# A change to a kernel

A Trainium2 kernel in Tile. Each change is traced through the code before it is run; then its result is given, and at the end why.

## The inputs

From the reference program:

~~~python
D_MODEL = 2048
BATCH = 1
SEQ = 256
DEPTH = 4
N_MIXERS = 3
RMS_EPS = 1e-6
RWKV_HEAD_DIM = 64
RWKV_HEADS = D_MODEL // RWKV_HEAD_DIM
DECAY_LORA = 96
AAA_LORA = 96
MV_LORA = 64
RWKV_LN_EPS = 64e-5
ATT_HEAD_DIM = 128
DILATED_CONFIG = ((128, 1), (512, 4), (2048, 16))
ATT_GROUPS = len(DILATED_CONFIG)
ATT_HEADS_PER_GROUP = D_MODEL // (2 * ATT_HEAD_DIM)
ATT_BRANCH = ATT_HEADS_PER_GROUP * ATT_HEAD_DIM
ATT_QKV = 3 * ATT_GROUPS * ATT_BRANCH
ATT_BLOCK = 128
ROPE_THETA = 500000.0
ROPE_DIM = ATT_HEAD_DIM // 4
POOL_WINDOWS = (2, 4, 8, 16)
POOL_WIDTH = D_MODEL
POOL_GROUP = POOL_WIDTH // len(POOL_WINDOWS)
kernel_name = "hybrid_rwkv7_dilated_attn_pool_trunk"
~~~

The reference program's inputs, by name, type and shape:

~~~text
x: float32 [1, 256, 2048]
positions: int32 [1, 256]
norm_w: float32 [4, 2048]
a_mu: float32 [2, 6, 2048]
a_w_in: float32 [2, 4, 2048, 2048]
a_w0: float32 [2, 2048]
a_w1: float32 [2, 2048, 96]
a_w2: float32 [2, 96, 2048]
a_a0: float32 [2, 2048]
a_a1: float32 [2, 2048, 96]
a_a2: float32 [2, 96, 2048]
a_k_k: float32 [2, 2048]
a_k_a: float32 [2, 2048]
a_r_k: float32 [2, 32, 64]
a_lnx_w: float32 [2, 2048]
a_lnx_b: float32 [2, 2048]
a_v0: float32 [1, 2048]
a_v1: float32 [1, 2048, 64]
a_v2: float32 [1, 64, 2048]
a_w_out: float32 [2, 2048, 2048]
b_w_in: float32 [1, 2048, 10240]
b_qn_w: float32 [1, 3, 128]
b_kn_w: float32 [1, 3, 128]
b_w_out: float32 [1, 1024, 2048]
c_w_in: float32 [1, 2048, 4096]
c_w_grp: float32 [1, 4, 512, 512]
c_scale: float32 [1, 2048]
c_w_out: float32 [1, 2048, 2048]
~~~

## The kernel

This version passes the check below. Parts that the changes do not touch are left out, as marked.

~~~python
import math
from contextlib import ExitStack
import numpy as np
import concourse.bass as bass
import concourse.tile as tile
from concourse import mybir
F32 = mybir.dt.float32
F32R = mybir.dt.float32r
I32 = mybir.dt.int32
AF = mybir.ActivationFunctionType
ALU = mybir.AluOpType
P = 128
D = 2048
S = 256
KT = D // P
NB = 256
RMS_EPS = 1e-6
LN_EPS = 64e-5
C = 64
NC_ = S // C
PRIO_D = 100
HLB = 3
QNB = 512
QHEADS = QNB // 128
# ... lines 25 to 30 left out
GROUPS = 3
DILATIONS = (1, 4, 16)
WINDOWS = (128, 512, 2048)
HEAD = 128
AHEADS = 8
BRANCH = AHEADS * HEAD
ROPE_HALF = 16
POOL_WIN = (2, 4, 8, 16)
VECS = (
# ... lines 40 to 44 left out
VIX = {v: i for i, v in enumerate(VECS)}
# ... lines 46 to 48 left out
for _n, _w in (("ident", 128), ("bd", 128), ("cent", 128), ("smask", 128),
               ("eye16", 256), ("scan", 256), ("rows", 4),
# ... lines 51 to 55 left out
def shape_constants():
# ... lines 57 to 61 left out
    put("ident", np.eye(P))
    blk = (p[:, None] // 64 == p[None, :] // 64).astype(np.float32)
    put("bd", blk)
    put("cent", np.eye(P) - blk / 64.0)
    put("rows", np.stack([p % 32 < 16, p % 32 >= 16, p % 64 < 32, p % 64 >= 32], 1))
# ... lines 67 to 69 left out
    put("eye16", np.broadcast_to(np.eye(16).reshape(1, 256), (P, 256)))
    put("scan", np.broadcast_to((np.arange(S) % C != 0)[None], (P, S)))
    inv = 500000.0 ** (-np.arange(0, 2 * ROPE_HALF, 2, dtype=np.float64) / (2 * ROPE_HALF))
    rc = np.stack([1.0 / np.minimum(np.arange(16) + 1, w) for w in POOL_WIN])
    put("rcnt", np.broadcast_to(rc.reshape(1, -1), (P, 64)))
# ... lines 75 to 77 left out
    for g, (w, d) in enumerate(zip(WINDOWS, DILATIONS)):
        for tt, off, n in ((0, g * 128, 128), (1, 3 * 128 + g * 256, 256)):
            dist = (tt * 128 + q) - k[:, :n]
            ok = (dist >= 0) & (dist <= w) & (dist % d == 0)
            c2[:, off:off + n] = np.where(ok, 0.0, -1e30)
    return c1, c2, np.ascontiguousarray(np.broadcast_to(inv[None], (P, ROPE_HALF)), np.float32)
class Trunk:
    def __init__(self, tc, ins, out, ctx, layers=(0, 1, 2, 3)):
        self.tc, self.nc, self.i, self.out, self.ctx = tc, tc.nc, ins, out, ctx
        self.layers = layers
        self.queue, self.active, self.pre, self.now = [], [], [], 0.0
        nc = self.nc
        pool = lambda name, bufs=1, **k: ctx.enter_context(tc.tile_pool(name=name, bufs=bufs, **k))
        self.cp = pool("cst")
        self.wp = pool("wts")
        self.xp = pool("mix")
        self.mp = pool("small")
        self.ps = pool("psm", space=bass.MemoryType.PSUM)
        self.dp = pool("drm", space=bass.MemoryType.DRAM)
        self.H = None
        self.hid = None
        self.load = 0.0
        self.xd = [self.dp.tile([KT // 2, P, 2, S], F32, name=f"xd{i}") for i in range(3)]
        self.rd = self.dp.tile([KT // 2, P, 2, S], F32, name="rd")
        self.vd = [self.dp.tile([KT // 2, P, 2, S], F32, name=f"vd{i}") for i in range(2)]
        self.yd = self.dp.tile([KT // 2, P, 2, S], F32, name="yd")
        self.zd = [self.dp.tile([KT // 2, P, 2, S], F32, name=f"zd{i}") for i in range(2)]
# ... lines 105 to 113 stand in the diff
        nc.vector.memset(self.ones, 1.0)
        self.eps = self.cp.tile([P, 5], F32, name="eps")
        nc.vector.memset(self.eps[:, 0:1], RMS_EPS)
        nc.vector.memset(self.eps[:, 1:2], LN_EPS)
        nc.vector.memset(self.eps[:, 2:3], 0.5 * LN_SHIFT * math.log(2.0))
        nc.vector.memset(self.eps[:, 3:4], -ZMIN)
        nc.vector.memset(self.eps[:, 4:5], 1e-24 * 2.0 ** LN_SHIFT)
        self.neg24 = self.cp.tile([P, 1], F32, name="neg24")
        nc.vector.memset(self.neg24, -1e-24)
        c1 = self.cp.tile([P, C1W], F32, name="c1")
        nc.sync.dma_start(c1, self.i["c1"])
        self.c1 = c1
# ... lines 126 to 135 stand in the diff
            nc.vector.tensor_scalar(self.omka[:, l * KT:(l + 1) * KT], self.prm[:, o:o + KT],
                                    -1.0, 1.0, op0=ALU.mult, op1=ALU.add)
        self.zb = self.cp.tile([P, 5 * KT], F32, name="zb")
        for q, key in enumerate((("w0", 0), ("a0", 0), ("w0", 1), ("a0", 1), ("v0",))):
            o = ix[key] * KT
            nc.vector.tensor_scalar_add(self.zb[:, q * KT:(q + 1) * KT], self.prm[:, o:o + KT],
                                        -ZMIN)
        self.zbix = {("w0", 0): 0, ("a0", 0): 1, ("w0", 1): 2, ("a0", 1): 3, ("v0",): 4}
    def cst(self, name):
        o, w = C1[name]
        return self.c1[:, o:o + w]
    def col(self, key, j):
        o = VIX[key] * KT + j
        return self.prm[:, o:o + 1]
    def split(self, src):
# ... lines 151 to 153 left out
        nc.scalar.copy(hi, src)
# ... lines 155 to 158 left out
        made = {}
        def xs(k):
            if k // 2 not in made:
                made[k // 2] = make(k // 2 * 2)
            hi, lo = made[k // 2]
            return hi[:, k % 2], lo[:, k % 2]
        return xs
# ... lines 166 to 172 stand in the diff
        nc.scalar.copy(whi, raw)
        nc.vector.tensor_tensor(wlo, raw, whi.bitcast(F32), op=ALU.subtract)
        return whi, wlo
    def tick(self, us):
        self.now += us
        self.load = max(0.0, self.load - us * self.RATE)
        slack = 0.0
        while True:
            if self.queue and self.queue[0][1]() and all(o[1] != "A" for o in self.active):
                self.active.append([self.queue.pop(0)[0], "A", None, self.now])
# ... lines 183 to 185 left out
            due = [it for it in self.active if it[2] is None and it[3] <= self.now + slack]
            due = [it for it in due if self.load < (self.CAPC if it[1] == "C" else self.CAP)]
# ... lines 188 to 190 left out
            it = min(due, key=lambda o: (o[1] != "C", o[3]))
# ... lines 192 to 212 left out
    def linear(self, wv, n_lo, n_hi, xs, consume, kt=KT, rounds=0, wide=False, then=None):
        nc = self.nc
        blocks = list(range(n_lo, n_hi, NB))
        ch, use = [], []
        while blocks:
            cols = blocks[:2 if wide and not use else 1]
            blocks = blocks[len(cols):]
            ch += [(wv, kc, c) for kc in range(kt // 4) for c in cols]
            use += [(cols, kc, not blocks) for kc in range(kt // 4)]
        got, self.pre = self.pre, []
        assert len(got) <= len(ch)
        done = 0
        if then:
            ch += [(then[0], kc, then[1]) for kc in range(self.AHEAD)]
        own = sum(len(c) for c, _, _ in use)
        pss = None
        for n, (cols, kc, final) in enumerate(use):
# ... lines 230 to 236 left out
            for k4 in range(4):
# ... lines 238 to 245 left out
                for ps, (whi, wlo) in zip(pss, ws):
                    for m in range(2):
# ... lines 248 to 250 left out
                        for q, (a, b) in enumerate(prod):
                            nc.tensor.matmul(ps[:, m], a, b,
                                             start=(k == 0 and m == 0 and q == 0),
                                             stop=(k == kt - 1 and q == 2),
                                             skip_group_check=True)
# ... lines 256 to 260 left out
    def linear_tokens(self, wv, blocks, xs, consume, then):
        nc = self.nc
        kper, nb = wv.shape[-2:]
        ch = [(wv, kc, c) for c in blocks for kc in range(KT // kper)]
# ... lines 265 to 286 left out
    def sigmoid(self, out, z, bias=None, scale=1.0):
        nc = self.nc
        nc.scalar.activation(out, z, AF.Relu, scale=scale,
                             bias=self.eps[:out.shape[0], 3:4] if bias is None else bias)
        self.sigmoid_tail(out)
    def square(self, x, first, last, direct=False):
        nc, sp = self.nc, self.sp
        if first:
            self.acc = None
            self.ss = self.ps.tile([P, S], F32, tag="sm", name="ss", bufs=2) if direct else None
            self.ssn = 0
            self.even = False
        sq = sp.tile([P, 2, S], F32, tag="sq", name="sq", bufs=8 if direct else 2)
# ... lines 300 to 304 left out
        def add(t, stop):
            for q in range(2):
                nc.tensor.matmul(self.ss, self.ones, t[:, q], start=self.ssn == 0,
                                 stop=stop and q == 1)
                self.ssn += 1
# ... lines 310 to 315 left out
            self.ss = self.ps.tile([P, S], F32, tag="sm", name="ss", bufs=2)
# ... lines 317 to 324 left out
    def token_scales(self):
        nc = self.nc
        self.rs = self.tp.tile([P, S], F32, tag="rs", name="rs", bufs=1)
        nc.scalar.activation(self.rs, self.ss, AF.Ln, scale=1.0 / D, bias=self.eps[:, 0:1])
        nc.scalar.activation(self.rs, self.rs, AF.Exp, scale=-0.5)
        sc = self.ps.tile([P, 2, 2], F32, tag="sm", name="ssc", bufs=2)
        for tt in range(2):
# ... lines 332 to 343 left out
        nc.scalar.activation(rs, self.ss, AF.Ln, scale=1.0 / D, bias=self.eps[:, 0:1])
        nc.scalar.activation(rs, rs, AF.Exp, scale=-0.5)
# ... lines 346 to 360 left out
            x = self.mp.tile([P, 2, S], F32, tag="io", name="xx", bufs=4)
# ... lines 362 to 370 left out
        self.hid_pool = self.hid.enter_context(self.phase("hid"))
    def stored(self, li):
        def load(k):
            t = self.mp.tile([P, 2, S], F32, tag="io", name="zl", bufs=4)
# ... lines 375 to 377 left out
    def out_proj(self, wv, xs, kt, li):
        nc = self.nc
        last = li == len(self.layers) - 1
        layer = None if last else self.layers[li + 1]
        late = not last and layer % 3 != 0
        xt, xs2 = [], {}
        src = self.i["xT"] if li == 0 else self.xd[li - 1]
        def consume(j, ps):
            xo = self.mp.tile([P, 2, S], F32, tag="io", name="xo", bufs=4)
            nc.sync.dma_start(xo, src[j // 2])
            xn = (self.sp if last or late else self.hid_pool).tile([P, 2, S], F32, tag="xn", name="xn", bufs=KT // 2)
            nc.vector.tensor_tensor(xn, xo, ps, op=ALU.add)
            nc.sync.dma_start((self.out if last else self.xd[li])[j // 2], xn)
            xt.append(xn)
            if not last:
                self.square(xn, j == 0, j == KT - 2)
        def ahead(k):
# ... lines 395 to 398 left out
            for q in range(2):
                w = self.col(("norm", layer), k // 2 * 2 + q)
                nc.scalar.activation(hi[:, q], xt[k // 2][:, q], AF.Copy, scale=w)
# ... lines 402 to 409 left out
        if late:
            w2 = self.i["b_qkv" if layer % 3 == 1 else "c_w_in"][0]
            then = (w2, 0, whole, True)
        self.linear(wv, 0, D, xs, consume, kt=kt, then=then)
# ... lines 414 to 421 left out
    def mix(self, l, m, k):
        nc = self.nc
        t = self.rp.tile([P, 2, S], F32, tag="mt", name="mt", bufs=2)
        if self.H is not None:
            self.hmake(k)
        else:
            h = []
            for q in range(2):
                h.append(self.rp.tile([P, 2, S], F32, tag="hl", name="hl", bufs=HLB))
                nc.sync.dma_start(h[q], self.hd[k // 2, :, q])
        for q in range(2):
            mu = self.col(("mu", l, m), k + q)
            if self.H is None:
# ... lines 435 to 441 stand in the diff
                                               op0=ALU.mult, op1=ALU.add)
        return t
    def mixer_inputs(self, l, m):
        def make(k):
            if self.H is None:
                return self.split(self.mix(l, m, k))
            with self.tc.manual_schedule(engines={mybir.EngineType.DVE}):
# ... lines 449 to 454 left out
    def lora_in(self, l, n, pool, w2, srcs):
# ... lines 456 to 459 left out
        w2[n] = a[w2n][li_]
        wt = pool.tile([P, KT, rank], F32, tag="l1", name="l1", bufs=2)
        nc.scalar.dma_start(wt, a[w1n][li_])
        u = self.ps.tile([P, 2, rank], F32, tag="sm", name="u", bufs=2)
        for k in range(0, KT, 2):
            x = self.mix(l, m, k)
            for q in range(2):
                for tt in range(2):
                    nc.tensor.matmul(u[:, tt], x[:, q, tt * P:(tt + 1) * P], wt[:, k + q],
                                     start=(k + q + tt == 0), stop=(k + q == KT - 1),
                                     skip_group_check=True)
            yield 0.7, 0.4
        t = self.rp.tile([P, 2, rank], F32, tag="mt", name="lt", bufs=2)
        if n == "w":
            self.sigmoid(t, u, scale=2.0)
            nc.vector.tensor_scalar(t, t, 2.0, -1.0, op0=ALU.mult, op1=ALU.add)
        else:
            nc.scalar.copy(t, u)
        yield 0.0, 3.0
        tp = self.ps.tile([P, S], F32, tag="sm", name="ltp", bufs=2)
        for tt in range(2):
            nc.tensor.transpose(tp[:rank, tt * P:(tt + 1) * P], t[:, tt], self.cst("ident"))
        r = self.rp.tile([rank, S], F32, tag="ls" + n, name="ls" + n, bufs=1)
        nc.scalar.copy(r, tp[:rank])
        srcs[n] = r
    def lora_out(self, out, w2, j, src, rank, key):
        nc = self.nc
        wt = self.rp.tile([rank, 2 * P], F32, tag="l2", name="l2", bufs=2)
        nc.scalar.dma_start(wt, w2[:, j * P:(j + 2) * P])
        z = self.ps.tile([P, 2, S], F32, tag="sm", name="z", bufs=2)
        for q in range(2):
            nc.tensor.matmul(z[:, q], wt[:, q * P:(q + 1) * P], src, start=True, stop=True)
        for q in range(2):
            o = self.zbix[key] * KT + j + q
            nc.scalar.activation(out[:, q], z[:, q], AF.Relu, bias=self.zb[:, o:o + 1])
    def sigmoid_tail(self, t):
        nc = self.nc
        nc.scalar.activation(t, t, AF.Exp, scale=-1.0, bias=self.eps[:t.shape[0], 3:4])
        nc.scalar.activation(t, t, AF.Ln, bias=1.0)
        nc.scalar.activation(t, t, AF.Exp, scale=-1.0)
    def drain(self):
        while self.queue or self.active:
            self.tick(0.5)
    def rwkv(self, l, li):
# ... lines 504 to 509 stand in the diff
            def take(j, ps):
                t = io("rvo")
                nc.scalar.copy(t, ps)
                nc.scalar.dma_start(dst[j // 2], t)
                have[m].add(j)
            return take
        take_r, take_k = keep(self.rd, 0), keep(self.kd, 1)
        def take_v(j, ps):
            t = io("rvo")
            if l == 0:
                nc.scalar.copy(t, ps)
            else:
                sg = io("sgv")
                self.lora_out(sg, w2["v"], j, srcs["v"], LORA_V, ("v0",))
                self.sigmoid_tail(sg)
                nc.sync.dma_start(t, self.vd[0][j // 2])
                nc.vector.tensor_tensor(t, t, ps, op=ALU.subtract)
                nc.vector.tensor_tensor(t, t, sg, op=ALU.mult)
                nc.vector.tensor_tensor(t, t, ps, op=ALU.add)
            nc.scalar.dma_start(self.vd[l][j // 2], t)
            def turn():
                vps = self.ps.tile([P, 2, 2, 2, C], F32, tag="ch", name="vps", bufs=2)
                for tt in range(2):
                    for q in range(2):
                        nc.tensor.matmul(vps[:, tt, :, q], t[:, q, tt * P:(tt + 1) * P],
# ... lines 535 to 542 stand in the diff
        def take_g(j, ps):
            s = io("gs")
            self.sigmoid(s, ps)
            nc.vector.tensor_tensor(s, s, ps, op=ALU.mult)
            have[3].add(j)
            if j in have[4]:
                y = io("yl")
                nc.sync.dma_start(y, self.yd[j // 2])
                nc.vector.tensor_tensor(y, y, s, op=ALU.mult)
                nc.sync.dma_start(self.zd[li % 2][j // 2], y)
                have[5].add(j)
            else:
                nc.scalar.dma_start(self.gd[j // 2], s)
        zs = self.stored(li)
        with self.phase(f"lora{l}") as lp:
            xs = self.mixer_inputs(l, 0)
            self.linear(win(0), 0, 2 * NB, xs, take_r, wide=True)
            self.queue += [(self.lora_in(l, n, lp, w2, srcs), lambda: True)
                           for n in (("w", "a") if l == 0 else ("w", "a", "v"))]
            self.queue.append((self.spill(), lambda: True))
            m, lo = self.order[0][:2]
            then = (win(m), lo, self.mixer_inputs(l, m), False)
            self.part(win(0), 2 * NB, D, xs, take_r, 1 if l == 0 else 2, then)
            self.drain()
        self.H = None
# ... lines 568 to 575 stand in the diff
                if n + 1 < len(self.order):
                    m2, lo2 = self.order[n + 1][:2]
                    then = (win(m2), lo2, self.mixer_inputs(l, m2), False)
                else:
                    then = (a["a_w_out"][l], 0,
                            lambda k: zs(k) if k // 2 * 2 in have[5] else None, True)
# ... lines 582 to 602 stand in the diff
        Wi = T("Wi", [P, 2, S], 1)
        for q in range(2):
            nc.vector.tensor_tensor_scan(Wi[:, q], self.cst("scan"), sg[:, q], 0.0,
                                         op0=ALU.mult, op1=ALU.add)
        W = T("W", [P, 2, NC_, C + 1], 1)
        nc.vector.memset(W[:, :, :, 0:1], 1.0)
        nc.scalar.activation(W[:, :, :, 1:], c3(Wi), AF.Exp, scale=-DECAY)
        nc.scalar.activation(Wi, Wi, AF.Exp, scale=DECAY)
        Wc = T("Wc", [P, 2, NC_], FLY)
        nc.vector.tensor_copy(Wc, W[:, :, :, C])
        kk = T("kk", [P, 2, S], 1)
        for q in range(2):
            nc.scalar.activation(kk[:, q], kt[:, q], AF.Square, scale=self.col(("k_k", l), j + q))
        yield 0.0, 5.0
        ssp = self.ps.tile([P, 2, S], F32, tag="sm", name="ssp", bufs=2)
        nc.tensor.matmul(ssp.rearrange("p q t -> p (q t)"), self.cst("bd"),
                         kk.rearrange("p q t -> p (q t)"), start=True, stop=True)
        nrm = sg[:, 0:2]
        nc.scalar.activation(nrm, ssp, AF.Relu, bias=self.neg24)
# ... lines 622 to 656 stand in the diff
                                     start=True, stop=True)
# ... lines 658 to 671 stand in the diff
            tps = self.ps.tile([P, NC_, P], F32, tag="sm", name="tps", bufs=2)
            for c in range(NC_):
                nc.tensor.transpose(tps[:, c], BK[:, q, c].rearrange("p b t -> p (b t)"),
# ... lines 675 to 830 stand in the diff
        self.cos = pool.tile([P, 2, ROPE_HALF], F32, name="cos")
        self.sin = pool.tile([P, 2, ROPE_HALF], F32, name="sin")
        with self.tc.tile_pool(name="rope", bufs=1) as tp:
            pi = tp.tile([P, 2], I32, name="pi")
            nc.scalar.dma_start(pi, self.i["pos"])
            invf = tp.tile([P, ROPE_HALF], F32, name="invf")
# ... lines 837 to 840 left out
            for tt in range(2):
                nc.vector.tensor_scalar_mul(ang[:, tt], invf, pf[:, tt:tt + 1])
            k = tp.tile([P, 2, ROPE_HALF], F32, name="k")
            big = 1.5 * 2.0 ** 23
            nc.vector.tensor_scalar(k, ang, 1.0 / (2 * math.pi), big, op0=ALU.mult, op1=ALU.add)
            nc.vector.tensor_scalar_add(k, k, -big)
            rest = 2 * math.pi
            for bits in (4, 12, 20, None):
                if bits is None:
# ... lines 850 to 853 left out
                nc.vector.scalar_tensor_tensor(ang, k, -part, ang, op0=ALU.mult, op1=ALU.add)
# ... lines 855 to 858 left out
            nc.vector.tensor_tensor(cosa, cosa, k, op=ALU.add)
# ... lines 860 to 865 left out
    def attention(self, li):
        nc, sp, tc = self.nc, self.sp, self.tc
        T = lambda tag, shape, bufs: sp.tile(shape, F32, tag=tag, name=tag, bufs=bufs)
# ... lines 869 to 876 left out
        for u in range(6):
            for q, (half, tr) in enumerate(((0, self.cos), (1, self.sin),
                                            (0, self.sin), (1, self.cos))):
                w = qkr[:, u, half * ROPE_HALF:(half + 1) * ROPE_HALF]
                nc.vector.tensor_tensor(tab[:, u, q], tr,
                                        w.unsqueeze(1).broadcast_to([P, 2, ROPE_HALF]),
# ... lines 883 to 894 left out
        heads = [2] * (AHEADS // 2)
# ... lines 896 to 900 left out
        def take(i, pss):
# ... lines 902 to 907 left out
            if part == 2:
                for tt in range(2):
                    for n, t in enumerate(tiles):
                        nc.scalar.activation(t[:, tt], pss[tt][:, n * S:(n + 1) * S], AF.Copy,
                                             scale=self.rsc[:, 0, tt:tt + 1])
# ... lines 913 to 921 left out
                    tp = self.ps.tile([P, 2, S], F32, tag="sm", name="tp", bufs=2)
# ... lines 923 to 933 left out
            t, s = (self.mp.tile([P, 2, S], F32, tag="io", name=n, bufs=4) for n in ("gt", "gs"))
# ... lines 935 to 939 left out
            z = self.mp.tile([P, 2, S], F32, tag="io", name="zg", bufs=4)
# ... lines 941 to 949 left out
    def qk_heads(self, part, g, pss, tab):
        nc, sp = self.nc, self.sp
        T = lambda tag, shape, bufs: sp.tile(shape, F32, tag=tag, name=tag, bufs=bufs)
# ... lines 953 to 955 left out
        for tt in range(2):
            sq = T("sq4", [P, QHEADS, HEAD], 2)
# ... lines 958 to 962 left out
        nc.scalar.activation(ss, ss, AF.Exp, scale=-0.5)
        qs = T("qs", [P, 2, QHEADS, HEAD], 2)
        for tt in range(2):
# ... lines 966 to 976 left out
    def attend(self, hd, ho, qkv, mask, oT):
        nc, sp = self.nc, self.sp
        T = lambda tag, shape, bufs: sp.tile(shape, F32, tag=tag, name=tag, bufs=bufs)
        qT, kT, vt = qkv
        scs = []
        for tt in range(2):
            n = P * (tt + 1)
            sc = T("sc", [P, GROUPS * S], 3)
# ... lines 985 to 988 left out
                sp_ = self.ps.tile([P, 512], F32, tag="sm", name="scp", bufs=2)
# ... lines 990 to 999 left out
            st = T("st", [P, 4], 3)
# ... lines 1001 to 1008 left out
        op = self.ps.tile([P, S], F32, tag="ch", name="op", bufs=2)
        for tt in range(2):
            sc, nb = scs[tt], GROUPS * (tt + 1)
# ... lines 1012 to 1014 left out
                tp = self.ps.tile([P, 4, P], F32, tag="sm", name="ptp", bufs=2)
                for b in range(b0, b1):
                    nc.tensor.transpose(tp[:, b - b0], sc[:, b * P:(b + 1) * P], self.cst("ident"))
# ... lines 1018 to 1020 left out
            for b in range(nb):
                g, kb = divmod(b, tt + 1)
# ... lines 1023 to 1027 left out
    def pooling(self, li):
        nc, sp = self.nc, self.sp
        T = lambda tag, shape, bufs: sp.tile(shape, F32, tag=tag, name=tag, bufs=bufs)
# ... lines 1031 to 1063 left out
        for g in range(4):
# ... lines 1065 to 1080 left out
            self.linear(wg, 0, 512, lambda k, g=g: (dhi[:, g * 4 + k], dlo[:, g * 4 + k]),
                        take_y, kt=4)
    def run(self):
# ... lines 1084 to 1098 left out
        for li, layer in enumerate(self.layers):
            kind = layer % 3
            kt = KT
# ... lines 1102 to 1106 left out
            else:
# ... lines 1108 to 1110 left out
                with self.phase(f"l{li}") as self.sp:
                    if kind == 1:
                        zs = self.attention(li)
                        wo, kt = self.i["b_w_out"][0], BRANCH // P
# ... lines 1115 to 1130 left out
_TOKENS = ["b_qkv"]
_PLAIN = ["a_w2", "a_a2", "a_v2"]
def host_layout(inputs):
# ... lines 1134 to 1137 left out
    for n in _BLOCKS + _TOKENS:
        w = g[n]
        nb, k = (QNB, 2) if n in _TOKENS else (NB, 4)
# ... lines 1141 to 1152 left out
    rows = []
# ... lines 1154 to 1186 left out
~~~

## The check

Each version is built for the chip and then run in the instruction-level simulator with its race detector on. The run must end, and the outputs must be finite and agree with the reference within bounds. A version can fail by a data race, a semaphore race, a deadlock, NaN or inf, wrong values, a read of memory that it has not written, or a refusal by the build. The simulator fills memory that was never written with NaN and refuses most reads of bytes that still belong to an earlier tile. Tile gives a tile its slot at its first write; tiles of one tag take their slots in the order in which the code first writes them, while other ready work may be reordered; a deadlock over slots is found when the kernel is built.

## Change 1, to the kernel above

~~~diff
--- before.py
+++ after.py
@@ -105,9 +105,10 @@
         self.hd = self.dp.tile([KT // 2, P, 2, 2, S], F32, name="hd")
         self.kd = self.dp.tile([KT // 2, P, 2, S], F32, name="kd")
         self.gd = self.dp.tile([KT // 2, P, 2, S], F32, name="gd")
-        self.vcd = self.dp.tile([KT // 2, S, 2 * P], F32, name="vcd")
-        self.ntd = [self.dp.tile([C, 2, 8, C], F32, name=f"ntd{i}") for i in range(2)]
-        self.pxd = [self.dp.tile([16, 64, 32], F32, name=f"pxd{i}") for i in range(2)]
+        self.bd_ = self.dp.tile([KT // 2, P, 2, S], F32, name="bd")
+        self.vcd = self.dp.tile([KT // 4, S, 2, 2, 2, C], F32, name="vcd")
+        self.ntd = [self.dp.tile([C, 2, 16, C], F32, name=f"ntd{i}") for i in range(2)]
+        self.pxd = [self.dp.tile([16, P, 32], F32, name=f"pxd{i}") for i in range(2)]
     def constants(self):
         nc = self.nc
         self.ones = self.cp.tile([P, P], F32, name="ones")
@@ -126,10 +127,6 @@
         self.prm = self.cp.tile([P, NV * KT], F32, name="prm")
         nc.sync.dma_start(self.prm, self.i["prm"])
         ix = VIX
-        n0, n1 = ix[("mu", 0, 0)], ix[("mu", 1, 5)] + 1
-        self.omm = self.cp.tile([P, 12 * KT], F32, name="omm")
-        nc.vector.tensor_scalar(self.omm, self.prm[:, n0 * KT:n1 * KT], -1.0, 1.0,
-                                op0=ALU.mult, op1=ALU.add)
         self.omka = self.cp.tile([P, 2 * KT], F32, name="omka")
         for l in range(2):
             o = ix[("k_a", l)] * KT
@@ -166,7 +163,7 @@
     def weights(self, wv, kc, n0):
         nc = self.nc
         k, nb = wv.shape[-2:]
-        raw = self.wp.tile([P, k, nb], F32, tag="raw", name="raw", bufs=4)
+        raw = self.wp.tile([P, k, nb], F32, tag="raw", name="raw", bufs=3)
         nc.sync.dma_start(raw, wv[n0 // nb, kc])
         whi = self.wp.tile([P, k, nb], F32R, tag="whi", name="whi", bufs=3)
         wlo = self.wp.tile([P, k, nb], F32R, tag="wlo", name="wlo", bufs=3)
@@ -435,7 +432,7 @@
                 nc.vector.scalar_tensor_tensor(t[:, q], h[q][:, 1], mu, h[q][:, 0],
                                                op0=ALU.mult, op1=ALU.add)
             else:
-                o = (l * 6 + m) * KT + k + q
+                o = m * KT + k + q
                 nc.scalar.activation(t[:, q], self.H[:, k + q, 1:], AF.Copy,
                                      scale=self.omm[:, o:o + 1])
                 nc.vector.scalar_tensor_tensor(t[:, q], self.H[:, k + q, 0:S], mu, t[:, q],
@@ -504,6 +501,10 @@
         nc = self.nc
         a = self.i
         w2, srcs, have = {}, {}, (set(), set(), set(), set(), set(), set())
+        self.omm = self.hid_pool.tile([P, 6 * KT], F32, name="omm")
+        o = VIX[("mu", l, 0)] * KT
+        nc.vector.tensor_scalar(self.omm, self.prm[:, o:o + 6 * KT], -1.0, 1.0,
+                                op0=ALU.mult, op1=ALU.add)
         win = lambda m: a["a_w_in"][l, m]
         io = lambda name: self.mp.tile([P, 2, S], F32, tag="io", name=name, bufs=4)
         def keep(dst, m):
@@ -535,8 +536,10 @@
                                          self.cst("cent"), start=True, stop=True)
                 vc = io("vc")
                 nc.scalar.copy(vc, vps.rearrange("p t h q v -> p t (h q v)"))
-                nc.scalar.dma_start(
-                    self.vcd[j // 2].rearrange("(t p) c -> p t c", p=P), vc)
+                for tt in range(2):
+                    nc.scalar.dma_start(
+                        self.vcd[j // 4, tt * P:(tt + 1) * P, :, :, j // 2 % 2],
+                        vc[:, tt].rearrange("p (h q v) -> p h q v", h=2, q=2))
                 have[2].add(j)
                 yield 0.9, 0.0
             self.active.append([turn(), "T", None, self.now + (1.0 if l == 0 else 3.0)])
@@ -568,8 +571,11 @@
         self.hid.close()
         takes = (take_r, take_k, take_v, take_g)
         with self.phase(f"scan{l}") as self.sp:
-            self.queue += [(self.heads(l, li, pr, w2, srcs, have),
-                            lambda pr=pr: 2 * pr in have[0] and 2 * pr in have[1])
+            grp = [[] for _ in range(KT // 4)]
+            st = {"chunks": 0, "BK": False, "NT": None, "Y": False}
+            self.queue += [(self.heads(l, li, pr, w2, srcs, have, grp[pr // 2], st),
+                            lambda pr=pr: (2 * pr in have[0] and 2 * pr in have[1]
+                                           and st["chunks"] >= pr // 2 - 1))
                            for pr in range(KT // 2)]
             for n, (m, lo, hi, rounds) in enumerate(self.order):
                 xs = then[2]
@@ -582,21 +588,19 @@
                 self.part(win(m), lo, hi, xs, takes[m], rounds, then)
             self.drain()
         return zs
-    def heads(self, l, li, pr, w2, srcs, have):
+    def heads(self, l, li, pr, w2, srcs, have, grp, st):
         nc, sp = self.nc, self.sp
         dma = nc.sync.dma_start
         T = lambda tag, shape, bufs: sp.tile(shape, F32, tag=tag, name=tag, bufs=bufs)
         c3 = lambda t: t.rearrange("p q (c t) -> p q c t", c=NC_)
         half = (slice(0, 64), slice(64, 128))
-        FLY = 3
+        FLY = 4
         j = 2 * pr
         sg = T("sg", [P, 4, S], 1)
         self.lora_out(sg[:, 0:2], w2["w"], j, srcs["w"], LORA_W, ("w0", l))
         self.lora_out(sg[:, 2:4], w2["a"], j, srcs["a"], LORA_W, ("a0", l))
         kt = T("kt", [P, 2, S], 1)
         dma(kt, self.kd[j // 2])
-        r = T("r", [P, 2, S], 1)
-        dma(r, self.rd[j // 2])
         yield 1.8, 1.5
         self.sigmoid_tail(sg)
         aa = sg[:, 2:4]
@@ -622,35 +626,51 @@
         nc.scalar.activation(nrm, nrm, AF.Ln, scale=float(2.0 ** LN_SHIFT),
                              bias=self.eps[:, 4:5])
         nc.scalar.activation(nrm, nrm, AF.Exp, scale=-0.5, bias=self.eps[:, 2:3])
-        kp = T("kp", [P, 2, S], FLY)
+        kp = T("kp", [P, 2, S], 1)
         for q in range(2):
             nc.vector.scalar_tensor_tensor(kk[:, q], kt[:, q], self.col(("k_k", l), j + q),
                                            nrm[:, q], op0=ALU.mult, op1=ALU.mult)
             nc.scalar.activation(kp[:, q], aa[:, q], AF.Identity,
                                  scale=self.col(("k_a", l), j + q),
                                  bias=self.omka[:, l * KT + j + q:l * KT + j + q + 1])
+        nc.vector.tensor_tensor(kp, kp, kt, op=ALU.mult)
+        nc.vector.tensor_tensor(aa, aa, kk, op=ALU.mult)
         yield 0.9, 3.0
-        nc.vector.tensor_tensor(kp, kp, kt, op=ALU.mult)
+        while st["BK"]:
+            yield 0.0, 1.0
+        st["BK"] = True
+        r = T("kt", [P, 2, S], 1)
+        dma(r, self.rd[j // 2])
         BK = T("BK", [P, 2, NC_, 2, C], 1)
         AR = T("AR", [P, 2, 2, NC_, 2, C], FLY)
         for hh, rows in enumerate(half):
             nc.vector.scalar_tensor_tensor(AR[rows, hh, :, :, 0, :], c3(kk)[rows], -1.0,
                                            W[rows, :, :, 0:C], op0=ALU.mult, op1=ALU.mult)
+        for q in range(2):
+            nc.vector.tensor_tensor(BK[:, q, :, q, :], c3(aa)[:, q], c3(Wi)[:, q], op=ALU.mult)
+            nc.vector.tensor_tensor(BK[:, q, :, 1 - q, :], c3(kp)[:, q], c3(Wi)[:, q],
+                                    op=ALU.mult)
+        yield 0.0, 3.0
+        for hh, rows in enumerate(half):
             nc.vector.tensor_tensor(AR[rows, hh, :, :, 1, :], c3(r)[rows], W[rows, :, :, 1:],
                                     op=ALU.mult)
-        nc.vector.tensor_tensor(aa, aa, kk, op=ALU.mult)
-        nc.vector.tensor_tensor(BK[:, :, :, 0, :], c3(aa), c3(Wi), op=ALU.mult)
-        nc.vector.tensor_tensor(BK[:, :, :, 1, :], c3(kp), c3(Wi), op=ALU.mult)
         for q in range(2):
             nc.vector.scalar_tensor_tensor(kp[:, q], r[:, q], self.col(("r_k", l), j + q),
                                            kp[:, q], op0=ALU.mult, op1=ALU.mult)
-        yield 0.0, 5.0
+        dma(self.bd_[j // 2], kp)
+        yield 0.0, 3.0
         yield "S", lambda: True
         mk = self.cst("smask")
-        NT = T("NT", [P, 8, C], 2)
-        MR = T("MR", [64, 2, 2, NC_, C], FLY)
+        if pr % 2 == 0:
+            while st["NT"] is not None:
+                yield 0.0, 1.0
+            st["NT"] = T("NT", [P, 16, C], 1)
+        NT = st["NT"]
+        n0 = pr % 2 * 8
+        MR = T("MR", [P, 2, NC_, C], FLY)
         for q in range(2):
             scs = [self.ps.tile([P, NC_, 2, C], F32, tag="sm", name="sc", bufs=2) for _ in half]
+            b, k = half[q], half[1 - q]
             for c in range(NC_):
                 for hh, rows in enumerate(half):
                     nc.tensor.matmul(scs[hh][:, c], BK[rows, q, c], AR[rows, hh, q, c],
@@ -658,14 +678,14 @@
             yield 1.8, 2.0
             for hh, rows in enumerate(half):
                 sc = scs[hh]
-                nc.scalar.copy(NT[rows, q * NC_:(q + 1) * NC_], sc[0:64, :, 0, :])
-                nc.vector.tensor_tensor(MR[:, q, hh], sc[0:64, :, 1, :],
-                                        mk[0:64, C:].unsqueeze(1).broadcast_to([64, NC_, C]),
+                nc.scalar.copy(NT[rows, n0 + q * NC_:n0 + (q + 1) * NC_], sc[b, :, 0, :])
+                nc.vector.tensor_tensor(MR[b, hh], sc[b, :, 1, :],
+                                        mk[b, C:].unsqueeze(1).broadcast_to([64, NC_, C]),
                                         op=ALU.mult)
                 nc.vector.tensor_tensor(
                     AR[half[1 - hh], hh, q].rearrange("p c a t -> p c (a t)"),
-                    sc[64:128].rearrange("p c a t -> p c (a t)"),
-                    mk[64:128].unsqueeze(1).broadcast_to([64, NC_, 2 * C]), op=ALU.mult)
+                    sc[k].rearrange("p c a t -> p c (a t)"),
+                    mk[k].unsqueeze(1).broadcast_to([64, NC_, 2 * C]), op=ALU.mult)
             yield 0.0, 1.0
         BT = T("BT", [P, 2, NC_, P], FLY)
         for q in range(2):
@@ -675,156 +695,189 @@
                                     self.cst("ident"))
             nc.scalar.copy(BT[:, q], tps)
         yield 0.9, 1.0
+        st["BK"] = False
+        grp.append((AR, MR, BT, Wc))
+        if pr % 2:
+            yield from self.group(l, li, pr // 2, have, grp, st)
+    def group(self, l, li, gr, have, grp, st):
+        nc, sp = self.nc, self.sp
+        dma = nc.sync.dma_start
+        T = lambda tag, shape, bufs: sp.tile(shape, F32, tag=tag, name=tag, bufs=bufs)
+        half = (slice(0, 64), slice(64, 128))
+        NT = st["NT"]
         yield "D", lambda: True
-        ntd, pxd = self.ntd[pr % 2], self.pxd[pr % 2]
+        ntd, pxd = self.ntd[gr % 2], self.pxd[gr % 2]
         for hh, rows in enumerate(half):
             dma(ntd[:, hh], NT[rows])
-        Nb = T("Nb", [64, 16, 16], 1)
+        Nb = T("Nb", [P, 16, 16], 1)
         for b in range(4):
             o = 16 * b
-            dma(Nb[16 * b:16 * b + 16],
+            dma(Nb[32 * b:32 * b + 32],
                 ntd[o:o + 16, :, :, o:o + 16].rearrange("i h n t -> (h n) i t"))
-        px = T("px", [64, 16, 2, 16], 1)
-        nc.scalar.copy(px[:, :, 0], self.cst("eye16")[0:64].rearrange("p (i t) -> p i t", i=16))
+        px_ = T("px", [P, 16, 32], 1)
+        px = px_.rearrange("p i (w t) -> p i w t", w=2)
+        nc.scalar.copy(px[:, :, 0], self.cst("eye16").rearrange("p (i t) -> p i t", i=16))
         yield 0.0, 7.0
-        tmp = T("tmp", [64, 64], 1)
+        tmp = T("tmp", [P, 64], 1)
         with self.tc.high_priority(PRIO_D):
             for i in range(15):
                 w = 15 - i
                 t = tmp[:, 0:(i + 1) * w].rearrange("p (a b) -> p a b", b=w)
                 dst = px[:, 0:i + 1, 0, i + 1:]
-                nc.vector.tensor_tensor(t, px[:, 0:i + 1, 0, i:i + 1].broadcast_to([64, i + 1, w]),
-                                        Nb[:, i:i + 1, i + 1:].broadcast_to([64, i + 1, w]),
+                nc.vector.tensor_tensor(t, px[:, 0:i + 1, 0, i:i + 1].broadcast_to([P, i + 1, w]),
+                                        Nb[:, i:i + 1, i + 1:].broadcast_to([P, i + 1, w]),
                                         op=ALU.mult)
                 nc.vector.tensor_tensor(dst, dst, t, op=ALU.add)
         nc.scalar.copy(px[:, :, 1], px[:, :, 0].rearrange("p i t -> p t i"))
-        dma(pxd.rearrange("i p w -> p i w"), px.rearrange("p i w t -> p i (w t)"))
-        pc = T("pc", [P, 16, 16], 1)
+        dma(pxd.rearrange("i p w -> p i w"), px_)
+        pc = T("px", [P, 16, 32], 1).rearrange("p n (w t) -> p (n w) t", w=2)
         for b in range(4):
             for hh in range(2):
                 o = 64 * hh + 16 * b
-                f = 16 * b + 8 * hh
-                dma(pc[o:o + 16], pxd[:, f:f + 8].rearrange("i n (w t) -> i (n w) t", w=2))
+                f = 32 * b + 16 * hh
+                dma(pc[o:o + 16], pxd[:, f:f + 16].rearrange("i n (w t) -> i (n w) t", w=2))
         yield 0.0, 14.0
         rowm = self.cst("rows")
-        PX = T("PX", [P, 8, 2, 32], 1)
+        PX = T("PX", [P, 16, 2, 32], 1)
         for o in range(2):
             nc.scalar.activation(PX[:, :, :, 16 * o:16 * o + 16],
                                  pc.rearrange("p (n w) t -> p n w t", w=2), AF.Copy,
                                  scale=rowm[:, o:o + 1])
         P0, X0 = PX[:, :, 0], PX[:, :, 1]
+        bank = lambda name: self.ps.tile([P, 16, 32], F32, tag="nt", name=name, bufs=2)
         def prod(fa, fb, kk_):
-            q_ = self.ps.tile([P, 8, 32], F32, tag="nt", name="q", bufs=2)
-            for n in range(8):
+            q_ = bank("q")
+            for n in range(16):
                 for o in range(0, P, 32):
                     nc.tensor.matmul(q_[o:o + 32, n], fa(o, n)[o:o + kk_], fb[o:o + kk_, n],
                                      start=True, stop=True)
             return q_
         zp = prod(lambda o, n: NT[:, n, o % 64:o % 64 + 32], X0, 16)
         yield 1.3, 2.0
-        Z = T("Z", [P, 8, 32], 1)
+        Z = T("px", [P, 16, 32], 1)
         nc.scalar.activation(Z, zp, AF.Copy, scale=rowm[:, 1:2])
         xp = prod(lambda o, n: P0[:, n], Z, 32)
         pp = prod(lambda o, n: Z[:, n], P0, 32)
-        yield 2.6, 2.0
+        yield 2.6, 2.5
         nc.vector.tensor_tensor(X0, X0, xp, op=ALU.add)
         nc.vector.tensor_tensor(P0, P0, pp, op=ALU.add)
-        zp = self.ps.tile([P, 8, 32], F32, tag="nt", name="zp", bufs=2)
-        for n in range(8):
+        zp = bank("zp")
+        for n in range(16):
             for b in (0, 64):
                 nc.tensor.matmul(zp[b + 32:b + 64, n], NT[b:b + 32, n, 32:], X0[b:b + 32, n],
                                  start=True, stop=True)
-        yield 0.7, 2.0
-        Z2 = T("Z", [P, 8, 32], 1)
+        st["NT"] = None
+        yield 1.0, 2.0
+        Z2 = T("px", [P, 16, 32], 1)
         for b in (0, 64):
             nc.scalar.copy(Z2[b + 32:b + 64], zp[b + 32:b + 64])
-        pp = self.ps.tile([P, 8, 32], F32, tag="nt", name="pp", bufs=2)
-        for n in range(8):
+        pp = bank("pp")
+        for n in range(16):
             for b in (0, 64):
                 nc.tensor.matmul(pp[b:b + 32, n], Z2[b + 32:b + 64, n], P0[b + 32:b + 64, n],
                                  start=True, stop=True)
-        Pm = T("P", [P, 8, C], 2)
+        yield 1.0, 1.5
+        yield "C", lambda: (4 * gr in have[2] and 4 * gr + 2 in have[2] and not st["Y"])
+        Pm = T("P", [P, 16, C], 1)
         for o in range(2):
             nc.scalar.activation(Pm[:, :, 32 * o:32 * o + 32], P0, AF.Copy,
                                  scale=rowm[:, 2 + o:3 + o])
-        yield 0.7, 1.5
         for b in (0, 64):
             nc.vector.tensor_copy(Pm[b:b + 32, :, 32:], pp[b:b + 32])
-        yield "C", lambda: j in have[2]
-        UV = T("UV", [P, NC_, 2, 2, C], 1)
-        SV = T("SV", [P, NC_, 2, 2, C], 1)
-        vv = self.vcd[j // 2].rearrange("(c p) v -> p c v", p=C)
-        flat = lambda t: t.rearrange("p c q v -> p c (q v)")
-        dma(flat(SV[64:128, :, 0]), vv[:, :, 0:P])
-        dma(flat(SV[0:64, :, 1]), vv[:, :, P:])
-        dma(UV[64:128].rearrange("p c h q v -> p c (h q v)"), vv)
+        vv = self.vcd[gr]
+        flat = lambda t: t.rearrange("p q s v -> p (q s v)")
+        def values(c):
+            SV = T("SV", [P, 2, 2, 2, C], 2)
+            UV = T("UV", [P, 2, 2, 2, C], 2)
+            vc = vv[c * C:(c + 1) * C]
+            dma(flat(SV[64:128, 0]), vc[:, 0].rearrange("p q s v -> p (q s v)"))
+            dma(flat(SV[0:64, 1]), vc[:, 1].rearrange("p q s v -> p (q s v)"))
+            for q in range(2):
+                dma(UV[half[1 - q], :, q], vc[:, :, q])
+            return SV, UV
+        Y = T("Y", [P, 2, 2, S], 1)
+        each = [(s, q, hh, rows) for s in range(2) for q in range(2)
+                for hh, rows in enumerate(half)]
+        SV, UV = values(0)
         for hh, rows in enumerate(half):
-            nc.vector.memset(SV[rows, 0, hh], 0.0)
-        Y = T("Y", [P, 2, S], 1)
-        each = [(q, hh, rows) for q in range(2) for hh, rows in enumerate(half)]
+            nc.vector.memset(SV[rows, hh], 0.0)
+        bank = lambda name: self.ps.tile([P, 2, 2, C], F32, tag="ch", name=name, bufs=2)
         for c in range(NC_):
-            xps = self.ps.tile([P, 2, C], F32, tag="ch", name="xps", bufs=2)
-            for q, hh, rows in each:
-                nc.tensor.matmul(xps[rows, q], AR[:, hh, q, c, 0, :], SV[:, c, hh, q, :],
+            xps = bank("xps")
+            for s, q, hh, rows in each:
+                nc.tensor.matmul(xps[rows, q, s], grp[s][0][:, hh, q, c, 0, :], SV[:, hh, q, s],
                                  start=True, stop=True)
-            yield 0.44, 1.3
-            X = T("X", [P, 2, C], 2)
+            nxt = values(c + 1) if c < NC_ - 1 else None
+            yield 0.5, 1.3
+            X = T("X", [P, 2, 2, C], 1)
             nc.scalar.copy(X, xps)
-            ups = self.ps.tile([P, 2, C], F32, tag="ch", name="ups", bufs=2)
-            for q, hh, rows in each:
-                nc.tensor.matmul(ups[rows, q], Pm[rows, q * NC_ + c], X[rows, q],
-                                 start=True, stop=True)
-            yield 0.33, 1.3
-            nc.vector.tensor_copy(UV[0:64, c, 0], ups[0:64])
-            nc.scalar.copy(UV[0:64, c, 1], ups[64:128])
-            if c < NC_ - 1:
-                sps = self.ps.tile([P, 2, C], F32, tag="ch", name="sps", bufs=2)
-                for q, hh, rows in each:
-                    nc.tensor.matmul(sps[rows, q], BT[:, q, c, 64 * hh:64 * hh + 64],
-                                     UV[:, c, hh, q, :], start=True, stop=True)
+            ups = bank("ups")
+            for s, q, hh, rows in each:
+                nc.tensor.matmul(ups[half[q], hh, s], Pm[rows, s * 8 + q * NC_ + c],
+                                 X[rows, q, s], start=True, stop=True)
+            yield 0.4, 1.6
+            nc.vector.tensor_copy(UV[0:64, :, 0], ups[0:64])
+            nc.scalar.copy(UV[64:128, :, 1], ups[64:128])
+            if nxt:
+                sps = bank("sps")
+                for s, q, hh, rows in each:
+                    nc.tensor.matmul(sps[rows, q, s], grp[s][2][:, q, c, 64 * hh:64 * hh + 64],
+                                     UV[:, hh, q, s], start=True, stop=True)
                 for hh, rows in enumerate(half):
-                    nc.vector.tensor_tensor(SV[rows, c + 1, hh], SV[rows, c, hh], sps[rows],
-                                            op=ALU.add)
-                    nc.vector.tensor_tensor(SV[rows, c + 1, hh], SV[rows, c + 1, hh],
-                                            Wc[rows, :, c:c + 1].broadcast_to([64, 2, C]),
-                                            op=ALU.mult)
-            yps = self.ps.tile([P, 2, C], F32, tag="ch", name="yps", bufs=2)
-            for q, hh, rows in each:
-                nc.tensor.matmul(yps[rows, q], SV[:, c, hh, q, :], AR[:, hh, q, c, 1, :],
-                                 start=(q == 0), stop=False, skip_group_check=True)
-            for q, hh, rows in each:
-                nc.tensor.matmul(yps[rows, q], UV[0:64, c, hh, q, :], MR[:, q, hh, c, :],
-                                 start=False, stop=True, skip_group_check=True)
-            yield 1.21, 1.3
-            nc.scalar.copy(Y[:, :, c * C:(c + 1) * C], yps)
+                    S_ = nxt[0][rows, hh]
+                    nc.vector.tensor_tensor(S_, SV[rows, hh], sps[rows], op=ALU.add)
+                    for s in range(2):
+                        nc.vector.tensor_tensor(
+                            S_[:, :, s], S_[:, :, s],
+                            grp[s][3][rows, :, c:c + 1].broadcast_to([64, 2, C]), op=ALU.mult)
+            yps = bank("yps")
+            for s, q, hh, rows in each:
+                nc.tensor.matmul(yps[rows, q, s], SV[:, hh, q, s], grp[s][0][:, hh, q, c, 1, :],
+                                 start=(s == 0 and q == 0), stop=False, skip_group_check=True)
+            for s, q, hh, rows in each:
+                nc.tensor.matmul(yps[rows, q, s], UV[half[q], hh, q, s],
+                                 grp[s][1][half[q], hh, c], start=False, stop=True,
+                                 skip_group_check=True)
+            yield 1.6, 1.5
+            st["Y"] = True
+            nc.scalar.copy(Y[:, :, :, c * C:(c + 1) * C], yps)
+            if nxt:
+                SV, UV = nxt
+        st["chunks"] += 1
         yield "E", lambda: True
         fl = lambda t: t.rearrange("p q t -> p (q t)")
-        sq = T("gsq", [P, 2, S], 1)
-        nc.scalar.activation(sq, Y, AF.Square)
-        v = self.mp.tile([P, 2, S], F32, tag="io", name="v", bufs=4)
-        dma(v, self.vd[l][j // 2])
-        gps = self.ps.tile([P, 2, S], F32, tag="ch", name="gps", bufs=2)
-        nc.tensor.matmul(fl(gps), self.cst("bd"), fl(sq), start=True, stop=True)
-        bps = self.ps.tile([P, 2, S], F32, tag="ch", name="bps", bufs=2)
-        nc.tensor.matmul(fl(bps), self.cst("bd"), fl(kp), start=True, stop=True)
-        yield 1.8, 2.5
-        nc.scalar.activation(sq, gps, AF.Ln, scale=1.0 / 64, bias=self.eps[:, 1:2])
-        nc.scalar.activation(sq, sq, AF.Exp, scale=-0.5)
-        nc.vector.tensor_tensor(v, v, bps, op=ALU.mult)
-        for q in range(2):
-            nc.vector.scalar_tensor_tensor(Y[:, q], Y[:, q], self.col(("lnw", l), j + q), sq[:, q],
-                                           op0=ALU.mult, op1=ALU.mult)
-            nc.vector.scalar_tensor_tensor(Y[:, q], v[:, q], self.col(("lnb", l), j + q), Y[:, q],
-                                           op0=ALU.add, op1=ALU.add)
-        have[4].add(j)
-        if j in have[3]:
-            g = self.mp.tile([P, 2, S], F32, tag="io", name="gl", bufs=4)
-            dma(g, self.gd[j // 2])
-            nc.vector.tensor_tensor(Y, Y, g, op=ALU.mult)
-            dma(self.zd[li % 2][j // 2], Y)
-            have[5].add(j)
-        else:
-            dma(self.yd[j // 2], Y)
+        for s in range(2):
+            j = 4 * gr + 2 * s
+            y = Y[:, :, s]
+            sq = T("gsq", [P, 2, S], 1)
+            nc.scalar.activation(sq, y, AF.Square)
+            v, kp = (self.mp.tile([P, 2, S], F32, tag="io", name=n, bufs=4) for n in ("v", "kb"))
+            dma(kp, self.bd_[j // 2])
+            dma(v, self.vd[l][j // 2])
+            gps = self.ps.tile([P, 2, S], F32, tag="ch", name="gps", bufs=2)
+            nc.tensor.matmul(fl(gps), self.cst("bd"), fl(sq), start=True, stop=True)
+            bps = self.ps.tile([P, 2, S], F32, tag="ch", name="bps", bufs=2)
+            nc.tensor.matmul(fl(bps), self.cst("bd"), fl(kp), start=True, stop=True)
+            yield 1.8, 2.5
+            nc.scalar.activation(sq, gps, AF.Ln, scale=1.0 / 64, bias=self.eps[:, 1:2])
+            nc.scalar.activation(sq, sq, AF.Exp, scale=-0.5)
+            nc.vector.tensor_tensor(v, v, bps, op=ALU.mult)
+            for q in range(2):
+                nc.vector.scalar_tensor_tensor(y[:, q], y[:, q], self.col(("lnw", l), j + q),
+                                               sq[:, q], op0=ALU.mult, op1=ALU.mult)
+                nc.vector.scalar_tensor_tensor(y[:, q], v[:, q], self.col(("lnb", l), j + q),
+                                               y[:, q], op0=ALU.add, op1=ALU.add)
+            have[4].add(j)
+            if j in have[3]:
+                g = self.mp.tile([P, 2, S], F32, tag="io", name="gl", bufs=4)
+                dma(g, self.gd[j // 2])
+                nc.vector.tensor_tensor(y, y, g, op=ALU.mult)
+                dma(self.zd[li % 2][j // 2], y)
+                have[5].add(j)
+            else:
+                dma(self.yd[j // 2], y)
+            yield 0.0, 1.5
+        st["Y"] = False
     def rope_tables(self):
         nc = self.nc
         pool = self.cp
~~~

### Trace

1. The hunks in order.
- DRAM: new `bd_`; `vcd` becomes [4,256,2,2,2,64]; `ntd` [64,2,16,64]; `pxd` [16,128,32].
- `omm` leaves `cp`; `rwkv` builds it in `hid_pool` as [P,96]; `mix` indexes `m * KT + k + q`.
- Tag "raw": bufs 4 to 3.
- `turn`: two DMAs into `vcd[j // 4, ..., j // 2 % 2]`.
- Queue: `grp`, `st`, gate on `st["chunks"]`.
- `heads`: FLY 4; `r` shares tag "kt"; "kp" has 1 slot and is spilled to `bd_`; `BK` halves swap with q; `NT` [P,16,64] serves two pairs; `MR` [P,2,4,64].
- `group`: solve on 128 partitions; tag "px" (1 slot) holds `px_`, `pc`, `Z`, `Z2`; "nt" tiles [P,16,32]; per-chunk `SV`/`UV`; "ch" tiles [P,2,2,64]; epilogue over s.

2. `omm`. It reads `prm[:, o:o+96]` from ("mu", l, 0); the old range of 12*KT from ("mu",0,0) to ("mu",1,5) makes the six rows contiguous. Largest index 5*16+15 = 95. It is read only when `self.H is not None`, and `self.H = None` precedes `self.hid.close()`. One case is open: `then` for `self.order[0]` is built earlier, but `mix` tests `self.H` at call time, which settles it.

3. "raw". Each `raw` is released after `whi` and `wlo` are formed in the same call of `weights`, so no call holds more than one for later code. Three slots only shorten the prefetch.

4. `vcd`. Writer: index [j//4, tokens, h, q, s, v] with s = j//2%2; source [128,2,2,64] matches. Reader `vc[:, 0]` is (q s v), 256 contiguous floats, into `SV[64:128, 0]` laid (q,s,v). `UV[half[1-q], :, q]` [64,h,s,v] takes `vc[:, :, q]`. Gate: `4*gr` and `4*gr+2` in `have[2]`, both writers traced first.

5. Tag "kt", 1 slot. Reads of `kt`: Square into `kk`, the `kk` normalise, `kp*kt`; all are written before `dma(r, ...)`. `r` is last read by the `r_k` product before `yield "S"`, and the next head starts only when no item is in stage "A". `aa*kk` moved ahead: `kp` reads `aa` on ScalarE first in code order, so Tile orders the overwrite. `kp` is read into `BK` before the `r_k` overwrite, then goes to `bd_[j//2]`, and `group` reads that index back.

6. Partition layout with swapped `BK`. For q: slot q = b (`aa*Wi`), slot 1-q = k. So score rows `half[q]` are b, `half[1-q]` are k, as `b, k = half[q], half[1-q]`. `MR[b, hh]`: q=0 fills partitions 0:64, q=1 64:128; read as `[half[q], hh, c]`. `BT` rows follow the same order; `UV[half[q]]` holds u and `UV[half[1-q]]` holds v, matching. `ups[half[q], hh, s]` is copied to `UV[0:64,:,0]` and `UV[64:128,:,1]`, consistent.

7. The mask. Old use: b rows took `mk[0:64, C:]`, k rows `mk[64:128]` full width. For q=1, k rows now take `mk[0:64]` full width and b rows `mk[64:128, C:]`. This is right only if "smask" repeats over the two halves in both column blocks. Its definition is left out; `mk[0:64, 0:C]` had no reader in the old printed code.

8. Solve indices. `Nb` partition 32b+16h+n; `pc` reads `pxd[:, 32b+16hh : +16]`; b=3, hh=1 gives 112:128. `NT` column n0+q*4+c equals `Pm` index s*8+q*4+c, as pr%2 = s and `grp` is appended in order. `tmp` needs at most 8*8 = 64.

9. Tag "px", 1 slot. `px_` last read by the DMA to `pxd`; `pc` written after, read by two activations into `PX`; `Z` then, read by `xp`, `pp`; `Z2` last. Each tile's readers need nothing from its successor, so the chain releases. Can two groups overlap here? Group g+1 needs the `NT` slot, freed after `zp`; its "D" entry could precede `Z2` only under scheduling lines left out, and two score stages lie between.

10. "nt", 2 slots, each 16*32*4 = 2048 bytes, one bank. Group g: zp, xp, pp, zp, `pp`. The last `pp` is now read after `yield "C"`. If group g+1 ran meanwhile, `xp` and `pp` would, in written order, need both slots. Group g's gate waits on `have[2]` and `st["Y"]`. Head pr is gated by `chunks >= pr//2 - 1`: pr 0 to 3 start freely, so group 1 may reach its solve while group 0 waits for v. Whether stage "D" is held until the "C" condition passes is in lines left out of `tick`. If not, group 1's third tile in written order needs `pp`'s slot whose reader comes later in code; Tile may reorder that ready copy, yet it needs `Pm`, a free slot, and `PX` (1 slot) has the same shape of hold. Not a certain cycle.

11. FLY 4. Heads of group g+2 start after group g's chunks end; `AR`, `MR`, `BT`, `Wc` of g are unread afterwards, so four live tiles suffice.

12. PSUM row tiles in one bank. The Trainium skill, PSUM — Partial Sum Buffer, states that two TensorE writes from different row tiles of one tiling mode to one bank and quadrant collide.
- Old `ups[rows, q]`: row tile hh wrote partitions `rows` only, so the two row tiles never shared a quadrant.
- New `ups[half[q], hh, s]` with operands `Pm[rows]`, `X[rows]`: trip q=0,hh=0 is row tile 0 into partitions 0:64, columns 0:64; the next trip q=0,hh=1 is row tile 64 into partitions 0:64, columns 128:192. Same tile (1024 bytes, one bank), same quadrants, different row tiles, back to back, only queue order between them.
- Old `yps` second loop always used `UV[0:64]`. New: q=0,hh=0 row tile 0 into 0:64; q=1,hh=0 row tile 64 into 0:64, two matmuls later. Again one bank and quadrant.
- The passing code keeps such writes apart: `scs` gives each `hh` its own tile.
This occurs on every schedule, first at group 0, c=0.

13. Accumulation in `yps`. `start` on s=0,q=0 for both hh clears each half's quadrants; other columns overwrite on clear bits; the second loop adds. `xps`, `sps` are single matmuls over full 128 rows.

14. `SV`, 2 slots: c and c+1 live; `values(c+2)` takes c's slot after `yps` of c is issued. State rows `[rows, hh]` come from the memset or the add, value rows from the DMA. DVE SBUF inputs start on equal partitions.

15. Space per partition: `AR` 8 KiB, 3 to 4 slots (+8); `BT` +4; `MR` 4 KiB*3 to 2 KiB*4 (-4); `kp` -4; `r` -2; `Y` +2; `PX` +2; "raw" -4. Net growth is small; the total cannot be formed.

16. Weighing. The row-tile writes of step 12 are certain and unseparated. Ahead of them, a build deadlock (step 10) or lack of space is possible only. The mask (step 7) would show later as wrong values. The forecast is a PSUM bank conflict at `ups`.

Verdict before the run: it fails with a data race (chance of passing: 27 in 100).

### Result

The version failed with a data race.

~~~text
PsumBankConflict: PSUM bank conflict (core 0): PE WRITE(ups_3418) and the earlier PE WRITE(ups_3418) both use PSUM bank 4, partitions 0-31, and nothing orders them: the earlier instruction is PE instruction #1964 and engine PE is only synchronized with PE instructions through #1953. PSUM collision: two Tensor Engine matmuls from different row tiles (stationary operands at SBUF partitions 0 and 64, tiling mode 64x64) write the same PSUM bank quadrant (partitions 0-63 and 0-63) without ordering. The PE array runs different row tiles of one tiling mode concurrently; on trn2 this is NRT error 1004 (PSUM_COLLISION) at 4 or more fp32 columns per matmul and silently wrong sums at 1-2 columns.
Prior Instruction I-3419 :  PE Matmult wait:S[Activation_49]>=268 out=[dt.float32@ups_3418_set:[[256, 64], [1, 64]]] in=[dt.float32@X_3416_set:[[256, 64], [1, 64]], dt.float32@P_3377_set:[[1024, 64], [1, 64]]] start_tensor_calc=True stop_tensor_calc=True tile_size=(64, 64) tile_position=(0, 0) 
Current Instruction I-3420 :  PE Matmult wait:S[DVE_49]>=369 out=[dt.float32@ups_3418_set+128:[[256, 64], [1, 64]]] in=[dt.float32@X_3416_set+16384:[[256, 64], [1, 64]], dt.float32@P_3377_set+65536:[[1024, 64], [1, 64]]] start_tensor_calc=True stop_tensor_calc=True tile_size=(64, 64) tile_position=(64, 0) 
~~~

## Trying a fix

Step 12 found it. The prior write, I-3419, is row tile 0 (`X`, `P` at partition 0) into `ups_3418`; the current write, I-3420, is row tile 64 (offsets 16384, 65536) at +128, both in bank 4, partitions 0-63. `yps` repeats the slip and needs one bank per q.

~~~diff
--- before.py
+++ after.py
@@ -814,9 +814,10 @@
             ups = bank("ups")
             for s, q, hh, rows in each:
-                nc.tensor.matmul(ups[half[q], hh, s], Pm[rows, s * 8 + q * NC_ + c],
+                nc.tensor.matmul(ups[rows, q, s], Pm[rows, s * 8 + q * NC_ + c],
                                  X[rows, q, s], start=True, stop=True)
             yield 0.4, 1.6
-            nc.vector.tensor_copy(UV[0:64, :, 0], ups[0:64])
-            nc.scalar.copy(UV[64:128, :, 1], ups[64:128])
+            for q in range(2):
+                nc.vector.tensor_copy(UV[half[q], 0, q], ups[0:64, q])
+                nc.scalar.copy(UV[half[q], 1, q], ups[64:128, q])
             if nxt:
                 sps = bank("sps")
@@ -831,15 +832,17 @@
                             S_[:, :, s], S_[:, :, s],
                             grp[s][3][rows, :, c:c + 1].broadcast_to([64, 2, C]), op=ALU.mult)
-            yps = bank("yps")
+            yps = [bank("yps") for _ in range(2)]
             for s, q, hh, rows in each:
-                nc.tensor.matmul(yps[rows, q, s], SV[:, hh, q, s], grp[s][0][:, hh, q, c, 1, :],
-                                 start=(s == 0 and q == 0), stop=False, skip_group_check=True)
+                nc.tensor.matmul(yps[q][rows, q, s], SV[:, hh, q, s],
+                                 grp[s][0][:, hh, q, c, 1, :],
+                                 start=(s == 0), stop=False, skip_group_check=True)
             for s, q, hh, rows in each:
-                nc.tensor.matmul(yps[rows, q, s], UV[half[q], hh, q, s],
+                nc.tensor.matmul(yps[q][rows, q, s], UV[half[q], hh, q, s],
                                  grp[s][1][half[q], hh, c], start=False, stop=True,
                                  skip_group_check=True)
             yield 1.6, 1.5
             st["Y"] = True
-            nc.scalar.copy(Y[:, :, :, c * C:(c + 1) * C], yps)
+            for q in range(2):
+                nc.scalar.copy(Y[:, q, :, c * C:(c + 1) * C], yps[q][:, q])
             if nxt:
                 SV, UV = nxt
~~~

In `ups`, row tile hh now writes only its own 64 partitions, and the four copies restore the `UV` layout. In `yps`, row tile q has its own bank, each cleared by its own `start`. The pair holds both "ch" slots across a yield, as `gps` and `bps` already do, and its copies need no later tile, so a slot cycle is unlikely. The unseen mask and values not yet compared remain the main risk. Chance of passing: 75 in 100.

The patched version passed the check.

The run confirms both parts together: `ups` by output rows, `yps` by bank. No run tested the `yps` hunk alone, since the failing run stopped at `ups`, and the patched version was not run on a chip. The patch cures the fault without ordering the matmuls. It gives up two-copy evacuation of `ups` (now four), the single `Y` copy (now two), and a "ch" slot free beside `yps`.

## Why change 1 failed

The rule is in the message and in the Trainium skill, PSUM — Partial Sum Buffer: two row tiles of one tiling mode must not write one bank and quadrant unordered. Before the change, `ups[rows, q]` gave each row tile its own partitions, and the second `yps` loop used only row tile 0 through `UV[0:64]`. These matmuls write 64 fp32 columns; by the skill page a chip raises error 1004 from 4 columns up (not run on a chip).

The trace in hindsight. Step 12 decided it and holds, for `yps` as well as `ups`, though no run reached the `yps` pair in its failing form. The failing version was built and began to run, which settles its space doubt and the slot-deadlock doubts of steps 9 and 10; the patched version, with one more "ch" tile per chunk, built too. Step 7 rested on the left-out definition of "smask". The patched version keeps those reads of `mk` and its outputs agree with the reference within bounds, so the mask serves both halves as the change needs.

To carry over. When a change alters the operand partitions or the PSUM output of matmuls that use 32 or 64 rows, list each matmul's operand start partition against its output bank and quadrants. Two different row tiles of one tiling mode must not write one bank and quadrant unless something orders the two writes. Separate PSUM tiles or separate output quadrants keep them apart.
